# A change to a kernel

A Trainium2 kernel in raw Bass. Each change is traced through the code before it is run; then its result is given, and at the end why.

## The inputs

From the reference program:

~~~python
D_MODEL = 1024
BATCH = 1
SEQ = 256
DEPTH = 2
D_CONV = D_MODEL
CONV_GROUPS = 8
SHORT_CONV_K = 3
D_RNN = D_MODEL
RNN_HEADS = 4
RNN_HEAD_DIM = D_RNN // RNN_HEADS
RNN_CONV_K = 4
LRU_C = 8.0
N_BRANCH = 2
D_FF = 2816
D_IN = 3 * D_CONV + 2 * D_RNN + N_BRANCH * D_MODEL
SPLITS = (D_CONV, 2 * D_CONV, 3 * D_CONV, 3 * D_CONV + D_RNN, 3 * D_CONV + 2 * D_RNN)
ALPHA = (2.0 * DEPTH) ** 0.25
BETA = (8.0 * DEPTH) ** -0.25
LN_EPS = 1e-5
DEPTH_2 = 1
CHUNK = 64
QBLK = 128
EPS = 1e-6
REC_HEADS = 4
REC_DK = 128
REC_DV = 128
REC_W = REC_HEADS * REC_DV
ATT_HEADS = 8
ATT_DH = 64
ATT_W = ATT_HEADS * ATT_DH
IDX_HEADS = 8
IDX_DIM = 64
TOPK_MAX = 256
NUM_BUCKETS = 32
MAX_DISTANCE = 128
N_GROUPS = 4
EXPERTS_PER_GROUP = 4
N_EXPERTS = N_GROUPS * EXPERTS_PER_GROUP
TOP_K_EXPERTS = 2
D_EXPERT = 512
MIX_W = REC_W + ATT_W
D_IN_2 = int(sum(IN_SIZES))
IN_OFFSETS = tuple(int(o) for o in np.cumsum(IN_SIZES)[:-1])
_drawn_inputs = setup_inputs
def setup_inputs(seed=0):
    out = dict(first_inputs(seed))
    for name, value in second_inputs(seed + 1).items():
        if name != "x":
            out[name + "_2"] = value
    return out
def setup_inputs(seed=0):
    import zlib
    import numpy as np
    out = dict(_drawn_inputs(seed))
    spreads = {}
    factors = {'b_merge': 2.964,
     'rg_b': 6.037,
     'norm1_g_2': 3.137,
     'norm2_g_2': 8.0,
     'lb_logits_2': 8.0,
     'rec_out_g_2': 8.0,
     'q_norm_g_2': 8.0,
     'k_norm_g_2': 8.0,
     'idx_k_norm_g_2': 3.952,
     'idx_k_norm_b_2': 4.735,
     'attn_out_g_2': 8.0,
     'b_rg_2': 8.0,
     'b_re_2': 42.444}
    for name, (base, spread) in spreads.items():
        noise = np.random.default_rng([zlib.crc32(name.encode()), seed]).standard_normal(out[name].shape)
        drawn = base * np.exp(spread * noise) if base else spread * noise
        out[name] = __import__('jax').numpy.asarray(drawn.astype(out[name].dtype))
    for name, factor in factors.items():
        out[name] = (out[name] * factor).astype(out[name].dtype)
    return out
~~~

## The kernel

This version passes the check below. Parts that the changes do not touch are left out, as marked.

~~~python
from contextlib import ExitStack
import numpy as np
import concourse.bass as bass
from concourse import mybir
F32 = mybir.dt.float32
F32R = mybir.dt.float32r
U8 = mybir.dt.uint8
U32 = mybir.dt.uint32
I32 = mybir.dt.int32
ALU = mybir.AluOpType
ACT = mybir.ActivationFunctionType
AX_X = mybir.AxisListType.X
AX_XY = mybir.AxisListType.XY
P = 128
T = 256
TT = T // P
D = 1024
KD = D // P
DEPTH = 2
D_FF = 2816
FFN_STEPS = D_FF // 256
HEADS = 4
# ... lines 23 to 33 left out
UNITS_LAYER = OFF_FFN2 + UNITS_FFN
# ... lines 35 to 38 left out
OFF_WOUT2 = 16
UNITS_2 = 20
UNITS = DEPTH * UNITS_LAYER + UNITS_2
# ... lines 42 to 79 left out
GATHER_BANKS = [(5, 6, 7), (2, 3, 4)]
# ... lines 81 to 83 left out
V_SC, V_RC, V_RCB, V_BM, V_RGB, V_A, NVEC = 0, 3, 7, 8, 10, 12, 13
# ... lines 85 to 88 left out
BANK_USES = [len(PROJ_UNITS[b::4]) for b in range(4)]
MERGE = [(kind, q) for kind in ("conv", "rnn", "wo") for q in range(4)]
ADA_PIECES = 12
# ... lines 92 to 99 stand in the diff
A_HEADS = 8
A_DH = 64
LEVELS = 8
# ... lines 103 to 126 left out
    for before, (g, u, _) in zip(steps, steps[1:]):
# ... lines 128 to 158 left out
def at(base_round, offset):
    return base_round + offset // RING, offset % RING
def build(nc, t, out):
    ctx = ExitStack()
    with ctx:
        def sb(name, shape, dt=F32, scope=ctx):
            return scope.enter_context(nc.sbuf_tensor(name, shape, dt))
# ... lines 166 to 171 left out
        xT = sb("xT", [P, KD, 2, T], F32R)
        xThi, xTlo = (xT[:, :, part, :] for part in range(2))
# ... lines 174 to 176 left out
        zero_w = sb("zero_w", [P, P], F32R)
# ... lines 178 to 188 left out
        eps = sb("eps", [P, 2])
# ... lines 190 to 197 left out
        def bank(b, a=0, e=512):
            return ps[:, b * 512 + a:b * 512 + e]
        def banks(b, n):
            return ps[:, b * 512:(b + n) * 512]
        def halves(b, n=1):
            return banks(b, n).rearrange("p (c t) -> p c t", t=T)
# ... lines 204 to 206 left out
        def xT_banks(i):
            return banks(2 * i, 2).rearrange("p (k t) -> p k t", t=P)
# ... lines 209 to 242 left out
        gate = sb("gate", [P, TT, 512], F32, b2)
        qk = sb("qk", [P, TT, 1024], F32, b2)
        av = sb("av", [P, TT, 512], F32, b2)
        iqT = sb("iqT", [P, 4, T], F32, b2)
        ikT = sb("ikT", [P, T], F32, b2)
        ikd = sb("ikd", [P, TT, P], F32, b2)
        cat = sb("cat", [P, TT, D], F32, b2)
        outg = sb("outg", [P, 1024], F32, b2)
        qkg = sb("qkg", [P, 4, A_DH], F32, b2)
        small = sb("small", [P, KD, 72], F32, b2)
        iw = sb("iw", [P, TT, 8], F32, b2)
        nrm = sb("nrm", [P, 4, 32], F32, b2)
# ... lines 255 to 258 left out
        spares = nrm[:, 0, 4:7]
        rec_scope = ExitStack()
        levels = sb("levels", [P, LEVELS, P], U8, rec_scope)
        qT = sb("qT", [P, HEADS, T], F32, rec_scope)
        fT = sb("fT", [P, HEADS, T], F32, rec_scope)
        kT = sb("kT", [P, HEADS, T], F32, rec_scope)
# ... lines 265 to 270 stand in the diff
        att_scope = ExitStack()
        score = sb("score", [P, 2, T], F32, att_scope)
        hank = sb("hank", [P, A_HEADS, T], F32, att_scope)
        qkT = sb("qkT", [P, 8, T], F32, att_scope)
        lg = sb("lg", [P, A_HEADS, T], F32, att_scope)
# ... lines 276 to 278 left out
        pT = qk[:, :, :].rearrange("p k (h t) -> p k h t", h=A_HEADS)
# ... lines 280 to 293 left out
        before = sort2[:, 0:8, :].rearrange("p a b -> p (a b)")
# ... lines 295 to 361 left out
        used = sem("used")
# ... lines 363 to 383 left out
        x_done = sem("x_done")
        xT_ps = sem("xT_ps")
        xThi_done = sem("xThi_done")
        xTlo_done = sem("xTlo_done")
# ... lines 388 to 409 left out
        ada_used = sem("ada_used")
        ev = {name: sem(name) for name in (
# ... lines 412 to 418 stand in the diff
            "rw_hi rw_split routeT_ps routeT route_ps rexp_in rexp2_in rexp2 "
            "tables_in h2_hi h2_lo picked rank_ps sorted begins xcur slots weighed oneh0 ucopy silT "
# ... lines 421 to 425 left out
        BASE = ROUND_2
        N_H1, N_CAT, N_H2 = 3 * DEPTH, 3 * DEPTH + 1, 3 * DEPTH + 2
        EVAC_HOLD = 4
        FFN_LAST = ((DEPTH - 1) * UNITS_LAYER + OFF_FFN2) // RING
        hilo = [xTlo[:, :, :].bitcast(F32), xThi[:, :, :].bitcast(F32)]
        SPAN = [P, T]
        def by_half(m, h):
# ... lines 433 to 439 stand in the diff
            return used, UNITS + n
        def expert_hi_done(p):
            return hi_done, UNITS + p + 1
# ... lines 443 to 447 left out
        def unit_split(eng, p):
            eng.wait_ge(lo_done, RING + UNITS + p + 1)
# ... lines 450 to 456 left out
        def pos(h):
            return h % 2 * 4 + h // 2
        def spans(i):
            return banks(4 - 4 * i, 2 + 2 * i).rearrange("p (h s) -> p h s", s=SPAN[i])
        def prob_banks(i):
            return banks(4 - 4 * i, 2 + 2 * i)
# ... lines 463 to 467 left out
        def sp_block2(sp):
            for p in range(6 * EXPERTS):
# ... lines 470 to 476 left out
                elif p == 5:
                    sp.wait_ge(x_done, 4 * N_H2 + 4)
# ... lines 479 to 487 left out
                src = t["experts"][bass.ds(e * 6 + j, 1), :, :]
                sp.dma_start(raws[p % RAWS], src.rearrange("o p n -> p (o n)")).then_inc(expert_loaded(p)[0], 16)
            for half in range(2):
                for i in range(TT):
                    cs = slice(512 * half, 512 * half + 512)
                    sp.wait_ge(ev["final"], 2 * half + i + 1)
                    sp.dma_start(out[0, i * P:(i + 1) * P, cs], x[:, i, cs]).then_inc(out_done, 16)
            sp.wait_ge(out_done, 16 * 2 * TT)
        def pool_block2(pool):
            pool.wait_ge(rows_free, 3 * DEPTH + 1)
            loads = [(amat[:, :, :], t["c_levels"]), (flip[:, :], t["c_flip"]),
# ... lines 499 to 506 stand in the diff
            pool.wait_ge(ev["h1_free"], 1)
            pool.dma_start(lnrow[:, 0, :], t["norm2_g_2"].partition_broadcast(P)).then_inc(ev["gain2_in"], 16)
# ... lines 509 to 515 stand in the diff
            pool.wait_ge(ev["rec_scaled"], 1)
            nc.gpsimd.tensor_tensor(cat[:, :, 0:512], cat[:, :, 0:512], gate[:, :, :], ALU.mult).then_inc(x_done, 2)
            pool.wait_ge(x_done, 4 * N_CAT + 4)
            pool.dma_start(rw[:, :, 0:4], t["w_rg_2"].rearrange("o (k p) n -> p (o k) n", p=P)).then_inc(ev["router_in"], 16)
            pool.dma_start(rw[:, :, 4:20], t["w_re_2"].rearrange("o (k p) n -> p (o k) n", p=P)).then_inc(ev["router_in"], 16)
            pool.dma_start(rbias[:, 0:4], t["b_rg_2"].partition_broadcast(P)).then_inc(ev["router_in"], 16)
            pool.dma_start(rbias[:, 4:20], t["b_re_2"].partition_broadcast(P)).then_inc(ev["router_in"], 16)
            pool.dma_start(before[:, :], t["c_before"]).then_inc(ev["tables_in"], 16)
            pool.dma_start(iota[:, :], t["c_iota"].partition_broadcast(P)).then_inc(ev["tables_in"], 16)
            pool.dma_start(sorts[:, :, :].rearrange("p a e -> p (a e)"),
                           t["c_sort"].partition_broadcast(P)).then_inc(ev["tables_in"], 16)
# ... lines 527 to 531 left out
            pool.dma_start(t["yd"][FAR_SLOT:FAR_SLOT + 1, :].rearrange("o (p c) -> (o p) c", c=P),
                           zero_w[0:KD, :].bitcast(F32)).then_inc(ev["zero_row"], 16)
# ... lines 534 to 544 left out
        def pe_block2(pe, cols_unit, tokens_unit, rows_unit, high_products, low_products, keep_busy, weights_ready):
# ... lines 546 to 571 left out
            def first_in_unit():
# ... lines 573 to 579 left out
                pe.wait_ge(xTlo_done, 4 * N_H1 + 4)
                for tile in range(2):
                    last = low_products(at(BASE, 0)[1], tile, range(KD), outs[tile], tile == 1)
                last.then_inc(used, 1)
            def level(n):
                pe.wait_ge(ev["lvl_ready"], n + 1)
# ... lines 586 to 591 left out
                for head in range(HEADS):
                    if n == LEVELS:
                        last = mm(bank(b, head * P, (head + 1) * P), k[:, head, 0:P], q[:, head, P:T], start=True, stop=True)
                        continue
                    for i in range(TT):
                        c = (head * 2 + i) * P
# ... lines 598 to 610 stand in the diff
                if u == 3:
                    pe.wait_ge(ev["mod"], 2)
                    pe.wait_ge(ev["table_in"], 32)
                    mm(ps[0:A_HEADS, 5 * 512:5 * 512 + HANK], table[:, HANK:], table[:, 0:HANK], start=True,
                       stop=True).then_inc(ev["rel_ps"], 1)
                    pe.wait_ge(ev["block2_in"], 16 * BLOCK2_LOADS)
                    for i in range(TT):
                        for k in range(KD):
                            for part in range(2):
                                last = mm(bank(6 + i, 0, 72), hilo[part][:, k, i * P:(i + 1) * P], small[:, k, :],
                                          start=k == 0 and part == 0, stop=k == KD - 1 and part == 1)
                    last.then_inc(ev["ik_ps"], 1)
                if 5 <= u < 5 + LEVELS + 1:
                    level(u - 5)
                if u == 5 + LEVELS:
# ... lines 626 to 664 stand in the diff
                    c = (4 * half + k) * P
                    last = nc.tensor.transpose(turned(b)[:, k, :], cat[:, i, c:c + P], eye[:, :])
                last.then_inc(xT_ps, 1)
            def wout(q):
                rows_unit(*at(BASE, OFF_WOUT2 + q), xThi[:, 2 * q:2 * q + 2], xTlo[:, 2 * q:2 * q + 2], q == 0, False)
            def wout_part(q, i, n, ks=range(2)):
                rnd, slot = at(BASE, OFF_WOUT2 + q)
                weights_ready(rnd, slot)
                for k in ks:
                    h, lo = (m[:, 2 * q + k, i * P:(i + 1) * P] for m in (xThi, xTlo))
                    cs = slice(k * D + n * 512, k * D + n * 512 + 512)
# ... lines 676 to 688 left out
            def weigh(i, heads):
                for h in heads:
                    for kb in range(i + 1):
                        head = h % 4 * 2 + h // 4
# ... lines 693 to 713 stand in the diff
            wout_part(1, 0, 1)
            pe.wait_ge(ev["lg1"], 2)
            for q in range(4):
                turn_probs(1, range(2 * q, 2 * q + 2))
                ins = wout_part(1, 1, q // 2, [q % 2])
            ins.then_inc(used, 1)
            pe.wait_ge(ev["pT1"], 1)
            weigh(1, range(0, 4))
            pe.wait_ge(x_done, 4 * N_CAT + 3)
# ... lines 723 to 726 left out
            pe.wait_ge(xTlo_done, 4 * N_CAT + 3)
# ... lines 728 to 730 left out
            pe.wait_ge(x_done, 4 * N_CAT + 4)
# ... lines 732 to 767 left out
            def gather(c, group):
                q, pair, part = 8 * c + group, group // 2, group % 2
# ... lines 770 to 907 left out
        def act_block2(act, turn, split_xT, silu, hid_hi):
            act_fn = nc.scalar.activation
            def modulation(r, b, count):
                act.wait_ge(ev["mod_ps"], count)
                act_fn(mod[:, 2048 * r:2048 * r + 2048], banks(b, 4), ACT.Copy).then_inc(ev["mod"], 1)
            modulation(2, 0, 1)
            for i in range(TT):
                act.wait_ge(ev["ss1"], i + 1)
                act_fn(cat[:, i, :], x[:, i, :], ACT.Square, accum_out=xsq[:, i, 0:1]).then_inc(ev["std1"], 1)
            act.wait_ge(ev["std1"], TT)
            act_fn(std[:, :, 0], xsq[:, :, 0], ACT.Sqrt, bias=eps[:, 1:2], scale=1.0 / D).then_inc(ev["std1"], 1)
            turn(FFN_LAST, UNITS_FFN - 1)
            for j, (i, b, _) in enumerate(H1_PIECES):
                ks, sl = slice(4 * b, 4 * b + 4), slice(i * P, (i + 1) * P)
                act.wait_ge(x_done, 4 * N_H1 + j + 1)
                act_fn(xThi[:, ks, sl], h1T[:, ks, sl], ACT.Copy).then_inc(xThi_done, 1)
            modulation(1, 4, 2)
# ... lines 925 to 932 stand in the diff
                if u < 2:
                    ins = act_fn(qT[:, 2 * c:2 * c + 2, :], src, ACT.Silu)
                elif u < 4:
                    ins = act_fn(fT[:, 2 * c:2 * c + 2, :], src, ACT.Tanh, scale=0.5)
# ... lines 937 to 940 left out
                elif u < 12:
                    o = (u - 8) * T
                    act_fn(qk[:, :, o:o + T], src, ACT.Copy)
                    if u == 8:
                        act.wait_ge(ev["rel_out"], 16)
# ... lines 946 to 953 stand in the diff
                if u == 3:
                    act.wait_ge(ev["rel_ps"], 1)
                    act_fn(relv, ps[0:A_HEADS, 5 * 512:5 * 512 + HANK], ACT.Copy).then_inc(ev["rel"], 1)
                    act.wait_ge(ev["rel"], 1)
                    act.dma_start(t["scratch"], relv).then_inc(ev["rel_out"], 16)
                elif u == 4:
                    act.wait_ge(ev["ik_mv"], 1)
                    act_fn(std[:, :, 0], mv[:, :, 1], ACT.Sqrt, bias=eps[:, 1:2]).then_inc(ev["ik_std"], 1)
# ... lines 962 to 989 stand in the diff
                act_fn(xThi[:, 4 * half:4 * half + 4, i * P:(i + 1) * P], turned(b), ACT.Copy).then_inc(xThi_done, 1)
            def exps(i):
                act.wait_ge(ev[f"lg{i}"], 1)
                for h in range(A_HEADS):
                    c = A_HEADS * i + h
                    if (i, h) == (1, A_HEADS // 2):
                        act.wait_ge(ev["lg1"], 2)
                    ins = act_fn(logits(i)[:, h, :], logits(i)[:, h, :], ACT.Exp, bias=soft[:, 0, c:c + 1],
                                 accum_out=soft[:, 1, c:c + 1])
                    if i == 1:
                        ins.then_inc(ev["exp1"], 1)
# ... lines 1001 to 1023 stand in the diff
            act.wait_ge(ev["att_ss"], 2)
            act_fn(nrm[:, 1, 24:32], nrm[:, 0, 24:32], ACT.Sqrt, bias=eps[:, 1:2]).then_inc(ev["att_std"], 1)
            cat_hi(3)
            def stream_squares(i, a, b):
                act_fn(asum[:, a:b], x[:, i, a:b], ACT.Square, accum_out=xsq[:, i, a // 512:a // 512 + 1]).then_inc(ev["ss2"], 1)
# ... lines 1029 to 1031 left out
            act_fn(std[:, 0, :], xsq[:, 0, 0:1], ACT.Sqrt, bias=eps[:, 1:2], scale=1.0 / D).then_inc(ev["std2"], 1)
            def expert_hi(p):
                if p < RING:
                    act.wait_ge(used, UNITS - (UNITS - 1 - p) % RING)
# ... lines 1036 to 1038 left out
                act_fn(splits[p % SPLITS][0], raws[p % RAWS], ACT.Copy).then_inc(hi_done, 1)
# ... lines 1040 to 1060 left out
            def select(c, pair):
                q = 8 * c + 2 * pair
                act.wait_ge(xT_ps, XT_DONE + q + 1)
                src = bank(GATHER_BANKS[c][q % 8 % 3]).rearrange("p (k t) -> p k t", k=2)
# ... lines 1065 to 1120 left out
            for q in range(EXPERTS + 1):
# ... lines 1122 to 1142 left out
                if q == EXPERTS:
                    act.wait_ge(ev["weighed"], 1)
                    unit_split(act, expert_unit(EXPERTS - 2, 4))
                    for i in range(TT):
                        act.wait_ge(back[i], 32)
                        act_fn(raw[:, 2, i * D:(i + 1) * D], raw[:, i, 0:D], ACT.Identity,
                               scale=rt[:, i, 33:34]).then_inc(ev["first_w"], 1)
# ... lines 1150 to 1154 left out
        def dve_block2(dve, pieces, turn, split_xT, hid_lo, refine):
# ... lines 1156 to 1158 left out
            def head_norms(count, n):
                v.tensor_scalar(nrm[:, 3, 0:count], nrm[:, 0, 0:count], 1.0 / n, RMS_EPS, ALU.mult, ALU.add)
                dve.drain()
                refine(nrm[:, 2, 0:count], nrm[:, 1, 0:count], nrm[:, 3, 0:count], newt[:, 0:count])
# ... lines 1163 to 1175 left out
            def h1_columns():
# ... lines 1177 to 1182 left out
                for j, (i, b, bank_no) in enumerate(H1_PIECES):
# ... lines 1184 to 1187 left out
                    ins.then_inc(x_done, 1)
                for j, (i, b, _) in enumerate(H1_PIECES):
                    ks, sl = slice(4 * b, 4 * b + 4), slice(i * P, (i + 1) * P)
                    dve.wait_ge(xThi_done, 4 * N_H1 + j + 1)
                    v.tensor_tensor(xTlo[:, ks, sl], h1T[:, ks, sl], xThi[:, ks, sl].bitcast(F32),
                                    ALU.subtract).then_inc(xTlo_done, 1)
# ... lines 1194 to 1197 left out
            for o in (UNITS_FFN - 2, UNITS_FFN - 1):
                turn(FFN_LAST, o)
            for m, val in ((suf, 1.0), (qdT, 0.0), (kdT, 0.0)):
# ... lines 1201 to 1207 stand in the diff
            dve.drain()
            def select(n):
                b = 4 + 2 * (n % 2)
                v.copy_predicated(amat[:, :, :], levels[:, n:n + 1, :].to_broadcast([P, 2 * HEADS, P]),
                                  banks(b, 2).rearrange("p (m t) -> p m t", t=P))
            def decays(n):
# ... lines 1214 to 1218 left out
                if n == LEVELS:
                    v.memset(tick[:, :], 0.0).then_inc(ev["lvl_ready"], 1)
                    return
                shape = [P, f.shape[1], h]
                v.tensor_tensor(s[:, :, 0, :], s[:, :, 0, :], f[:, :, 1, h - 1:h].to_broadcast(shape),
                                ALU.mult).then_inc(ev["lvl_ready"], 1)
# ... lines 1225 to 1231 stand in the diff
                    dve.wait_ge(ev["ik_ps"], 1)
                    for i in range(TT):
                        v.bn_stats(stats[:, i, 0, :], bank(6 + i, 0, A_DH))
                        v.tensor_scalar(iw[:, i, :], bank(6 + i, A_DH, 72), float(np.float32(A_HEADS ** -0.5)),
# ... lines 1236 to 1240 left out
                if n == 0:
                    dve.wait_ge(ev["evac"], 4)
# ... lines 1243 to 1249 left out
                    ins.then_inc(ev["lvl_ready"], 1)
# ... lines 1251 to 1262 left out
                    for i in range(TT):
                        v.tensor_tensor(ikd[:, i, 0:A_DH], ikd[:, i, 0:A_DH], qkg[:, 3, :], ALU.add)
                    dve.drain()
                    v.tensor_copy(ikd[:, :, A_DH:], ikd[:, :, 0:A_DH]).then_inc(ev["ik_norm"], 1)
                elif 0 < n <= LEVELS:
# ... lines 1268 to 1299 stand in the diff
                v.tensor_scalar(sc, rl[:, 0, :], iw[:, i, 0:1], None, ALU.mult)
                dve.drain()
# ... lines 1302 to 1315 stand in the diff
                    dve.drain()
                v.tensor_scalar(sc, sc, -(BIG + TAKEN) / 2, -1.0e30, ALU.is_gt, ALU.mult)
                dve.drain()
            def mask(i):
                dve.wait_ge(ev[f"lg{i}_ps"], 1)
                n = SPAN[i]
                step = A_HEADS // (i + 1)
                for h in range(0, A_HEADS, step):
                    hs, cs = slice(h, h + step), slice(A_HEADS * i + h, A_HEADS * i + h + step)
                    v.tensor_tensor(logits(i)[:, hs, :], spans(i)[:, hs, :],
                                    score[:, i:i + 1, 0:n].to_broadcast([P, step, n]), ALU.add)
                    dve.drain()
                    v.tensor_reduce(soft[:, 2, cs], logits(i)[:, hs, :], AX_X, ALU.max)
                    dve.drain()
                    v.tensor_scalar(soft[:, 0, cs], soft[:, 2, cs], -1.0, None, ALU.mult).then_inc(ev[f"lg{i}"], 1)
            def cat_lo(j):
                half, i, b = CAT_TURNS[j]
                dve.wait_ge(xThi_done, 4 * N_CAT + j + 1)
                ks, sl = slice(4 * half, 4 * half + 4), slice(i * P, (i + 1) * P)
                v.tensor_tensor(xTlo[:, ks, sl], turned(b), xThi[:, ks, sl].bitcast(F32), ALU.subtract).then_inc(xTlo_done, 1)
            def shares(i):
                cs = slice(A_HEADS * i, A_HEADS * i + A_HEADS)
                if i == 0:
                    dve.wait_ge(ev["exp0"], 1)
                else:
                    dve.wait_ge(ev["exp1"], A_HEADS)
# ... lines 1342 to 1347 left out
            def mean_square(i):
                ns, cs = slice(16 + 8 * i, 24 + 8 * i), slice(A_HEADS * i, A_HEADS * i + A_HEADS)
                v.scalar_tensor_tensor(nrm[:, 0, ns], nrm[:, 0, ns], 1.0 / A_DH, soft[:, 0, cs], ALU.mult,
                                       ALU.mult).then_inc(ev["att_ss"], 1)
            def first_mean_square():
                shares(0)
                head_squares(0)
                dve.drain()
# ... lines 1356 to 1371 stand in the diff
                dve.wait_ge(ev["att_std"], i + 1)
                refine(nrm[:, 2, ns], nrm[:, 1, ns], nrm[:, 3, ns], newt[:, 0:8])
                v.tensor_tensor(nrm[:, 2, ns], nrm[:, 2, ns], soft[:, 2, cs], ALU.mult)
                dve.drain()
            def att_rows(i):
# ... lines 1377 to 1383 left out
                v.tensor_tensor(cat[:, i, 512:], cat[:, i, 512:], outg[:, 512:], ALU.mult).then_inc(x_done, 1)
# ... lines 1385 to 1387 left out
            for kb in range(2):
                ins = v.tensor_copy(pT[:, kb, 0:4].rearrange("p h t -> p (h t)"), bank(2 * kb))
            ins.then_inc(ev["pT1"], 1)
# ... lines 1391 to 1396 stand in the diff
            head_squares(1)
            dve.drain()
            mean_square(1)
# ... lines 1400 to 1407 left out
            def stream_part(i, a, b):
                cs = slice(a, b)
                v.tensor_tensor(cat[:, i, cs], banks(4 + 2 * i, 2)[:, cs], row(mod, 2)[:, cs], ALU.mult)
                dve.drain()
                v.tensor_tensor(x[:, i, cs], x[:, i, cs], cat[:, i, cs], ALU.add).then_inc(ev["x2"], 1)
# ... lines 1413 to 1492 left out
            def h2_lo(half):
                cs = slice(512 * half, 512 * half + 512)
# ... lines 1495 to 1606 left out
            def select(c, pair):
                q = 8 * c + 2 * pair + 1
                dve.wait_ge(xT_ps, XT_DONE + q + 1)
                src = bank(GATHER_BANKS[c][q % 8 % 3]).rearrange("p (k t) -> p k t", k=2)
# ... lines 1611 to 1642 left out
            def near_sum(i, half):
                dve.wait_ge(ev["first_w"], i + 1)
                cs = slice(512 * half, 512 * half + 512)
# ... lines 1646 to 1744 left out
            for half in range(2):
                cs = slice(512 * half, 512 * half + 512)
# ... lines 1747 to 1773 left out
        def _(pool):
            for l in range(DEPTH):
                for v, name, n in ((V_SC, "sc_w", 3), (V_RC, "rc_w", 4), (V_RCB, "rc_b", 1), (V_BM, "b_merge", 2),
                                   (V_RGB, "rg_b", 2), (V_A, "a_param", 1)):
                    src = t[name][l:l + 1]
                    src = src.rearrange("o g (k c) -> (o g k) c", c=P) if len(src.shape) == 3 \
# ... lines 1780 to 1805 left out
        def _(pe):
# ... lines 1807 to 1883 left out
            def tokens_unit(rnd, slot, xh, xl, b):
                weights_ready(rnd, slot)
                for i in range(TT):
                    o = bank(b, i * T, (i + 1) * T)
                    for k in range(KD):
                        wh, wl = whi[:, slot, k * 256:(k + 1) * 256], wlo[:, slot, k * 256:(k + 1) * 256]
                        h, lo = xh[:, k, i * P:(i + 1) * P], xl[:, k, i * P:(i + 1) * P]
                        nc.tensor.matmul(o, h, wh, start=k == 0, stop=False)
                        nc.tensor.matmul(o, h, wl, start=False, stop=False)
                        last = nc.tensor.matmul(o, lo, wh, start=False, stop=k == KD - 1)
                last.then_inc(used, 1)
# ... lines 1895 to 1911 left out
            def last_rows(units, parts, before, third_first):
                def part(j, bank_no):
# ... lines 1914 to 2055 left out
        def _(act):
# ... lines 2057 to 2062 left out
            def turn(base, o):
                split(*at(base, o + RING))
# ... lines 2065 to 2075 left out
            def rest_of(u, base, o):
                act.wait_ge(used, unit_no(*at(base, o)) + 1)
                src = banks(2 * u, 2).rearrange("p (c part t) -> p c part t", part=2, t=T)[:, :, 1, :]
# ... lines 2079 to 2119 left out
            for l in range(DEPTH):
# ... lines 2121 to 2125 left out
                with act.Fori(0, 2) as hf:
# ... lines 2127 to 2130 left out
                    for u, (name, a) in enumerate(HALF):
                        turn(base, u)
                        if name == "gates":
                            for c in range(4):
                                act_fn(tt_[:, c, :], halves(4, 4)[:, 4 + c, :], ACT.Tanh, bias=now[:, V_RGB + 1, c:c + 1],
                                       scale=0.5)
                            act.drain()
                            for c in range(4):
                                ins = act_fn(tt_[:, c, :], tt_[:, c, :], ACT.Tanh, bias=now[:, V_A, c:c + 1],
                                             scale=now[:, V_A, c:c + 1])
# ... lines 2141 to 2215 left out
            def turn(base, o):
                split(*at(base, o + RING))
# ... lines 2218 to 2587 left out
~~~

## The check

Each version is built for the chip and then run in the instruction-level simulator with its race detector on. The run must end, and the outputs must be finite and agree with the reference within bounds. A version can fail by a data race, a semaphore race, a deadlock, NaN or inf, wrong values, a read of memory that it has not written, or a refusal by the build. The simulator fills memory that was never written with NaN and refuses most reads of bytes that still belong to an earlier tile.

## Change 1, to the kernel above

~~~diff
--- before.py
+++ after.py
@@ -92,8 +92,8 @@
 ADA_STEPS = {0: (None, None), 1: (0, None), 2: (1, None), 3: (2, 3), 4: (4, None), 5: (5, 6), 6: (7, None), 7: (8, 9),
              8: (10, None), 9: (11, None), 10: (None, None)}
 NCONST = 6 * DEPTH + 3
-IN2_COLS = [0, 256, 512, 768, 1536, 1792, 1024, 1280, 2048, 2304, 2560, 2816, 3072, 3328, 3584, 3840]
-BLOCK2_LOADS = 9
+IN2_COLS = [0, 256, 512, 768, 1536, 1792, 1024, 1280, 2048, 2304, 2560, 2816, 3584, 3840, 3072, 3328]
+BLOCK2_LOADS = 11
 TOPK = 64
 BIG = 3.0e38
 TAKEN = 3.3e38
@@ -265,6 +265,7 @@
         suf = sb("suf", [P, HEADS, T], F32, rec_scope)
         qdT = sb("qdT", [P, HEADS, T], F32, rec_scope)
         kdT = sb("kdT", [P, HEADS, T], F32, rec_scope)
+        sb("below_amat", [P, 256], F32, rec_scope)
         amat = sb("amat", [P, 2 * HEADS, P], F32, rec_scope)
         across = sb("across", [P, HEADS, P], F32, rec_scope)
         rec_scope.close()
@@ -412,7 +413,7 @@
             "mod_ps mod "
             "block2_in gain2_in table_in hank_in router_in rel_out "
             "ss1 std1 diag x2 ss2 std2 half2 h1_free "
-            "evac lvl_ready lvl_ps rec_in recv_ps rec_sq rec_ss rec_std "
+            "evac lvl_ready lvl_ps rec_in recv_ps rec_ss rec_std "
             "ik_ps ik_mv ik_std ik_norm ikT_ps ikT qk_ss qk_std qk_norm qkT_ps qkT "
             "rel_ps rel sc0_ps sc1_ps relu0 relu1 lg0_ps lg1_ps lg0 lg1 exp0 exp1 lg_ps0 lg_ps1 "
             "rec_norm rec_scaled pT0 pT1 pT1_b av0_ps av1_ps att_sq att_ss att_std "
@@ -433,7 +434,7 @@
             return m[:, :, :].rearrange("p a t -> p (a t)").rearrange("p (b two s) -> p b two s", two=2, s=h)
         def row(m, n):
             return m[:, n * D:(n + 1) * D]
-        AV_BANK = [6, 0]
+        AV_BANK = [4, 0]
         FFN_DONE = DEPTH * 2 * FFN_STEPS
         XT_DONE = 4 * (N_H2 + 1)
         def expert_used(n):
@@ -499,8 +500,9 @@
                      (outg[:, 0:512], t["rec_out_g_2"].partition_broadcast(P)),
                      (outg[:, 512:], t["attn_out_g_2"].partition_broadcast(P)),
                      (small[:, :, :], t["w_in_2"].rearrange("o (k p) n -> p (o k) n", p=P)[:, :, 4096:4168])]
-            loads += [(qkg[:, n, :], t[name].partition_broadcast(P)) for n, name in
-                      enumerate(("q_norm_g_2", "k_norm_g_2", "idx_k_norm_g_2", "idx_k_norm_b_2"))]
+            loads += [(qkg[:, 2 + n, :], t[name].partition_broadcast(P)) for n, name in enumerate(("idx_k_norm_g_2", "idx_k_norm_b_2"))]
+            loads += [(qkg[h * A_DH:h * A_DH + A_DH, n, 0:1], t[name].rearrange("o c -> c o"))
+                      for n, name in enumerate(("q_norm_g_2", "k_norm_g_2")) for h in range(2)]
             assert len(loads) == BLOCK2_LOADS
             for dst, src in loads:
                 pool.dma_start(dst, src).then_inc(ev["block2_in"], 16)
@@ -509,7 +511,7 @@
             pool.dma_start(table[:, 0:HANK], t["c_onehot"]).then_inc(ev["table_in"], 16)
             pool.dma_start(table[:, HANK:], t["rel_bias_2"]).then_inc(ev["table_in"], 16)
             pool.wait_ge(ev["rel_out"], 16)
-            pool.wait_ge(ev["rec_in"], 1)
+            pool.wait_ge(ev["lvl_ready"], LEVELS + 1)
             sc = t["scratch"]
             pool.dma_start(hank[:, :, :], bass.AP(tensor=sc.tensor, offset=sc.offset, ap=[[1, P], [HANK, A_HEADS], [1, T]])
                            ).then_inc(ev["hank_in"], 16)
@@ -598,13 +600,13 @@
                         sl = slice(i * P, (i + 1) * P)
                         last = mm(banks(b, 2)[:, c:c + P], k[:, head, sl], q[:, head, sl], start=True, stop=True)
                 last.then_inc(ev["lvl_ps"], 1)
-            for u in range(16):
+            for u in range(14):
                 if u >= EVAC_HOLD:
                     pe.wait_ge(ev["evac"], u - EVAC_HOLD + 1)
                 b = u % EVAC_HOLD
                 if u == 0:
                     first_in_unit()
-                elif u < 4 or u >= 14:
+                elif u < 4 or u >= 12:
                     cols_unit(*at(BASE, u), xThi, xTlo, [bank(b, 0, T), bank(b, T)])
                 else:
                     tokens_unit(*at(BASE, u), xThi, xTlo, b)
@@ -626,39 +628,47 @@
                     for i in range(TT):
                         last = nc.tensor.transpose(bank(5, i * P, (i + 1) * P), ikd[:, i, :], eye[:, :])
                     last.then_inc(ev["ikT_ps"], 1)
+            def head_rows(h):
+                return slice(64 * (h % 2), 64 * (h % 2) + 64)
             pe.wait_ge(ev["rec_in"], 1)
+            pe.wait_ge(ev["ikT"], 1)
+            pe.wait_ge(ev["evac"], 14)
+            for i in range(TT):
+                for h in range(A_HEADS):
+                    last = mm(spans(i)[:, pos(h), :], iqT[head_rows(h), h // 2, i * P:(i + 1) * P],
+                              ikT[head_rows(h), 0:SPAN[i]], start=True, stop=True)
+                last.then_inc(ev[f"sc{i}_ps"], 1)
             for head in range(HEADS):
                 hs = slice(head * P, (head + 1) * P)
                 mm(bank(6)[:, hs], amat[:, 2 * head, :], vtok[:, 0, hs], start=True, stop=True)
                 mm(bank(7)[:, hs], amat[:, 2 * head + 1, :], vtok[:, 1, hs], start=True, stop=False)
                 last = mm(bank(7)[:, hs], across[:, head, :], vtok[:, 0, hs], start=False, stop=True)
             last.then_inc(ev["recv_ps"], 1)
-            def head_rows(h):
-                return slice(64 * (h % 2), 64 * (h % 2) + 64)
-            pe.wait_ge(ev["ikT"], 1)
-            pe.wait_ge(ev["evac"], 16)
-            for i in range(TT):
-                for h in range(A_HEADS):
-                    last = mm(spans(i)[:, pos(h), :], iqT[head_rows(h), h // 2, i * P:(i + 1) * P],
-                              ikT[head_rows(h), 0:SPAN[i]], start=True, stop=True)
-                last.then_inc(ev[f"sc{i}_ps"], 1)
             LAST_IN_BANK = [[max(h for h in range(A_HEADS) if pos(h) * SPAN[i] // 512 == b) for b in range(2 + 2 * i)]
                             for i in range(TT)]
             def bias(i):
-                pe.wait_ge(ev[f"relu{i}"], 1)
                 for b in range(2 + 2 * i):
-                    mm(bank(4 - 4 * i + b), zero_w[:, :], xT[:, 0].rearrange("p a t -> p (a t)"), start=True, stop=False)
+                    mm(bank(4 - 4 * i + b), zero_w[:, :], zero_w[:, :].unsqueeze(1).to_broadcast([P, 4, P]), start=True, stop=False)
                 for h in range(A_HEADS):
                     mm(spans(i)[:, pos(h), :], flip[:, :], hank[:, h, T - SPAN[i]:T], start=False, stop=False)
-            pe.wait_ge(ev["hank_in"], 16)
-            bias(0)
+            pe.wait_ge(ev["relu1"], 1)
             pe.wait_ge(ev["qk_norm"], 1)
-            pe.wait_ge(ev["relu1"], 1)
             for i in range(TT):
                 for k in range(8):
                     last = nc.tensor.transpose(xT_banks(i)[:, k, :], qk[:, i, k * P:(k + 1) * P], eye[:, :])
             last.then_inc(ev["qkT_ps"], 1)
+            pe.wait_ge(ev["relu0"], 1)
+            pe.wait_ge(ev["hank_in"], 16)
+            bias(0)
             pe.wait_ge(ev["qkT"], 1)
+            def attend(i):
+                for h in range(A_HEADS):
+                    last = mm(spans(i)[:, pos(h), :], qkT[head_rows(h), h // 2, i * P:(i + 1) * P],
+                              qkT[head_rows(h), 4 + h // 2, 0:SPAN[i]], start=False, stop=h in LAST_IN_BANK[i])
+                last.then_inc(ev[f"lg{i}_ps"], 1)
+            attend(0)
+            for u in range(2):
+                tokens_unit(*at(BASE, 14 + u), xThi, xTlo, u)
             def turn_cat(j):
                 half, i, b = CAT_TURNS[j]
                 for k in range(4):
@@ -693,21 +703,17 @@
                         last = mm(bank(AV_BANK[i], h * A_DH, (h + 1) * A_DH), pT[:, kb, h, :],
                                   av[:, kb, head * A_DH:(head + 1) * A_DH], start=kb == 0, stop=kb == i)
                 return last
-            for i in range(TT):
-                for h in range(A_HEADS):
-                    last = mm(spans(i)[:, pos(h), :], qkT[head_rows(h), h // 2, i * P:(i + 1) * P],
-                              qkT[head_rows(h), 4 + h // 2, 0:SPAN[i]], start=False, stop=h in LAST_IN_BANK[i])
-                last.then_inc(ev[f"lg{i}_ps"], 1)
-                if i == 0:
-                    bias(1)
-                    pe.wait_ge(x_done, 4 * N_CAT + 2)
-                    turn_cat(0)
-                    turn_cat(1)
             pe.wait_ge(ev["exp0"], 1)
             turn_probs(0, range(A_HEADS))
-            pe.wait_ge(xTlo_done, 4 * N_CAT + 2)
+            pe.wait_ge(ev["evac"], 16)
+            bias(1)
+            attend(1)
+            pe.wait_ge(x_done, 4 * N_CAT + 2)
+            turn_cat(0)
+            turn_cat(1)
             pe.wait_ge(ev["pT0"], 1)
             weigh(0, range(A_HEADS)).then_inc(ev["av0_ps"], 1)
+            pe.wait_ge(xTlo_done, 4 * N_CAT + 2)
             pe.wait_ge(ev["att_sq"], 1)
             wout(0)
             wout_part(1, 0, 0)
@@ -925,8 +931,11 @@
             def root(dst, src, count, n, event):
                 act_fn(nrm[:, dst, 0:count], nrm[:, src, 0:count], ACT.Sqrt, bias=eps[:, 1:2],
                        scale=1.0 / n).then_inc(ev[event], 1)
-            for u in range(16):
-                turn(BASE, u)
+            for u in range(14):
+                if u < 13:
+                    turn(BASE, u)
+                else:
+                    act.wait_ge(used, UNITS - UNITS_2 + u + 1)
                 src = halves(u % EVAC_HOLD)
                 c = u % 2
                 cs = slice(c * T, (c + 1) * T)
@@ -946,8 +955,6 @@
                     elif u > 9:
                         act.wait_ge(ev["qk_ss"], u - 9)
                     ins = act_fn(squares[:, u % 2, :].rearrange("p (i c) -> p i c", i=TT), src, ACT.Square)
-                elif u < 14:
-                    ins = act_fn(av[:, :, cs], src, ACT.Copy)
                 else:
                     ins = act_fn(iqT[:, 2 * c:2 * c + 2, :], src, ACT.Copy)
                 ins.then_inc(ev["evac"], 1)
@@ -962,28 +969,41 @@
                 elif u == 12:
                     act.wait_ge(ev["qk_ss"], 4)
                     root(1, 0, 32, A_DH, "qk_std")
-                elif u == 14:
-                    act.wait_ge(ev["ikT_ps"], 1)
-                    act_fn(ikT[:, :], bank(5, 0, T), ACT.Copy).then_inc(ev["ikT"], 1)
-            act.wait_ge(ev["recv_ps"], 1)
-            act_fn(cat[:, :, 512:], banks(6, 2).rearrange("p (i c) -> p i c", i=TT), ACT.Square).then_inc(ev["rec_sq"], 1)
+            act.wait_ge(ev["lvl_ps"], LEVELS + 1)
+            act_fn(across[:, :, :].rearrange("p a t -> p (a t)"), bank(4 + 2 * (LEVELS % 2)), ACT.Copy).then_inc(ev["rec_in"], 1)
+            act.wait_ge(ev["ikT_ps"], 1)
+            act_fn(ikT[:, :], bank(5, 0, T), ACT.Copy).then_inc(ev["ikT"], 1)
             for i in range(TT):
                 act.wait_ge(ev[f"sc{i}_ps"], 1)
                 act_fn(logits(i), spans(i), ACT.Relu).then_inc(ev[f"relu{i}"], 1)
-                if i == 0:
-                    act.wait_ge(ev["rec_ss"], 1)
-                    root(1, 0, 8, P, "rec_std")
+            def rec_squares(i):
+                for h in range(HEADS):
+                    c = HEADS * i + h
+                    act_fn(cat[:, i, 512 + h * P:512 + (h + 1) * P], bank(6 + i, h * P, (h + 1) * P), ACT.Square,
+                           accum_out=nrm[:, 0, c:c + 1]).then_inc(ev["rec_ss"], 1)
+            act.wait_ge(ev["recv_ps"], 1)
+            rec_squares(0)
             act.wait_ge(ev["qkT_ps"], 1)
             for i in range(TT):
-                ins = act_fn(qkT[:, :, i * P:(i + 1) * P], xT_banks(i), ACT.Copy)
+                for part in range(2):
+                    ins = act_fn(qkT[:, 4 * part:4 * part + 4, i * P:(i + 1) * P], xT_banks(i)[:, 4 * part:4 * part + 4], ACT.Copy,
+                                 scale=qkg[:, part, 0:1])
             ins.then_inc(ev["qkT"], 1)
-            act.wait_ge(ev["rec_norm"], 1)
-            for i in range(TT):
-                for h in range(HEADS):
-                    c = HEADS * i + h
-                    ins = act_fn(cat[:, i, h * P:(h + 1) * P], bank(6 + i, h * P, (h + 1) * P), ACT.Identity,
-                                 scale=nrm[:, 2, c:c + 1])
-            ins.then_inc(ev["rec_scaled"], 1)
+            rec_squares(1)
+            act.wait_ge(ev["rec_ss"], TT * HEADS)
+            root(1, 0, 8, P, "rec_std")
+            turn(BASE, 13)
+            def attention_values(u):
+                act.wait_ge(used, UNITS - UNITS_2 + u + 1)
+                act_fn(av[:, :, (u - 14) * T:(u - 13) * T], halves(u - 14), ACT.Copy).then_inc(ev["evac"], 1)
+            def scale_rec():
+                act.wait_ge(ev["rec_norm"], 1)
+                for i in range(TT):
+                    for h in range(HEADS):
+                        c = HEADS * i + h
+                        ins = act_fn(cat[:, i, h * P:(h + 1) * P], bank(6 + i, h * P, (h + 1) * P), ACT.Identity,
+                                     scale=nrm[:, 2, c:c + 1])
+                ins.then_inc(ev["rec_scaled"], 1)
             def cat_hi(j):
                 half, i, b = CAT_TURNS[j]
                 act.wait_ge(xT_ps, 4 * N_CAT + j + 1)
@@ -1001,23 +1021,26 @@
                 if i == 0:
                     ins.then_inc(ev["exp0"], 1)
             act_fn(spare[:, :], eps[:, 0:1], ACT.Exp)
+            exps(0)
+            attention_values(14)
+            scale_rec()
+            attention_values(15)
+            act.wait_ge(ev["lg_ps0"], 1)
+            act_fn(pT[:, 0:1].rearrange("p k h t -> p (k h t)"), prob_banks(0), ACT.Copy).then_inc(ev["pT0"], 1)
             cat_hi(0)
             cat_hi(1)
-            exps(0)
-            act.wait_ge(ev["lg_ps0"], 1)
-            act_fn(pT[:, 0:1].rearrange("p k h t -> p (k h t)"), prob_banks(0), ACT.Copy).then_inc(ev["pT0"], 1)
+            turn(BASE, 14)
+            turn(BASE, 15)
             act.wait_ge(ev["av0_ps"], 1)
             act_fn(araw[:, :], bank(AV_BANK[0]), ACT.Copy)
             act_fn(asq[:, 0, :], bank(AV_BANK[0]), ACT.Square).then_inc(ev["att_sq"], 1)
+            exps(1)
+            turn(BASE, OFF_WOUT2)
             act_fn(spares[:, 0:1], eps[:, 0:1], ACT.Sqrt)
             act.wait_ge(ev["att_ss"], 1)
             act_fn(nrm[:, 1, 16:24], nrm[:, 0, 16:24], ACT.Sqrt, bias=eps[:, 1:2]).then_inc(ev["att_std"], 1)
-            act_fn(spares[:, 1:2], eps[:, 0:1], ACT.Exp)
-            turn(BASE, OFF_WOUT2)
-            exps(1)
             act.wait_ge(ev["lg_ps1"], 4)
             act_fn(pT[:, 0, 4:8].rearrange("p h t -> p (h t)"), bank(1), ACT.Copy).then_inc(ev["pT1_b"], 1)
-            act_fn(spares[:, 2:3], eps[:, 0:1], ACT.Sqrt)
             cat_hi(2)
             act.wait_ge(ev["av1_ps"], 1)
             act_fn(asq[:, 1, :], bank(AV_BANK[1]), ACT.Square).then_inc(ev["att_sq"], 1)
@@ -1201,7 +1224,7 @@
                 v.memset(m[:, :, :], val)
             v.tensor_scalar(lbt[:, 3, :], lbt[:, 1, :], -1.0, None, ALU.mult)
             dve.wait_ge(ev["block2_in"], 16 * BLOCK2_LOADS)
-            v.tensor_scalar(qkg[:, 0, :], qkg[:, 0, :], A_DH ** -0.5, None, ALU.mult)
+            v.tensor_scalar(qkg[:, 0, 0:1], qkg[:, 0, 0:1], A_DH ** -0.5, None, ALU.mult)
             v.tensor_copy(levels[:, :, :], amat[:, :, :])
             dve.drain()
             v.memset(amat[:, :, :], 0.0)
@@ -1225,7 +1248,7 @@
                 dve.drain()
                 v.tensor_tensor(f[:, :, 1, :], f[:, :, 1, :], f[:, :, 0, h - 1:h].to_broadcast(shape), ALU.mult)
                 dve.drain()
-            for u in range(16):
+            for u in range(13):
                 turn(BASE, u)
                 n = u - 4
                 if u == 3:
@@ -1268,32 +1291,18 @@
                     dve.wait_ge(ev["lvl_ps"], n)
                     select(n - 1)
                     decays(n)
+                if u == 6:
+                    dve.wait_ge(ev["evac"], 6)
+                    v.tensor_tensor(gate[:, :, :], gate[:, :, :], outg[:, 0:512].unsqueeze(1).to_broadcast([P, TT, 512]), ALU.mult)
                 if 8 <= u < 12:
                     dve.wait_ge(ev["evac"], u + 1)
                     sums = nrm[:, 0, 0:32].rearrange("p (i m) -> p i m", i=TT)[:, :, 4 * (u - 8):4 * (u - 8) + 4]
                     v.tensor_reduce(sums, squares[:, u % 2, :].rearrange("p (i m c) -> p i m c", i=TT, c=A_DH), AX_X,
                                     ALU.add).then_inc(ev["qk_ss"], 1)
-                elif u == 13:
-                    dve.wait_ge(ev["qk_std"], 1)
-                    head_norms(32, A_DH)
-                    qkf = qk[:, :, :].rearrange("p i c -> p (i c)").rearrange("p (m c) -> p m c", c=A_DH)
-                    v.tensor_tensor(qkf, qkf, nrm[:, 2, 0:32].unsqueeze(2).to_broadcast([P, 32, A_DH]), ALU.mult)
-                elif u == 14:
-                    dve.wait_ge(ev["lvl_ps"], LEVELS + 1)
-                    v.tensor_copy(across[:, :, :].rearrange("p a t -> p (a t)"),
-                                  bank(4 + 2 * (LEVELS % 2))).then_inc(ev["rec_in"], 1)
-                    dve.drain()
-                    for i in range(TT):
-                        for half in range(2):
-                            part = qkf[:, 16 * i + 8 * half:16 * i + 8 * half + 8, :]
-                            ins = v.tensor_tensor(part, part, qkg[:, half:half + 1, :].to_broadcast([P, A_HEADS, A_DH]),
-                                                  ALU.mult)
-                    ins.then_inc(ev["qk_norm"], 1)
-                    for i in range(TT):
-                        v.tensor_tensor(gate[:, i, :], gate[:, i, :], outg[:, 0:512], ALU.mult)
-            dve.wait_ge(ev["rec_sq"], 1)
-            v.tensor_reduce(nrm[:, 0, 0:8].rearrange("p (i m) -> p i m", i=TT),
-                            cat[:, :, 512:].rearrange("p i (m c) -> p i m c", c=P), AX_X, ALU.add).then_inc(ev["rec_ss"], 1)
+            dve.wait_ge(ev["qk_std"], 1)
+            head_norms(32, A_DH)
+            qkf = qk[:, :, :].rearrange("p i c -> p (i c)").rearrange("p (m c) -> p m c", c=A_DH)
+            v.tensor_tensor(qkf, qkf, nrm[:, 2, 0:32].unsqueeze(2).to_broadcast([P, 32, A_DH]), ALU.mult).then_inc(ev["qk_norm"], 1)
             def head_sums(i):
                 rl, sc = logits(i), score[:, i, 0:SPAN[i]]
                 dve.wait_ge(ev[f"relu{i}"], 1)
@@ -1302,14 +1311,12 @@
                 for h in range(1, A_HEADS):
                     v.scalar_tensor_tensor(sc, rl[:, pos(h), :], iw[:, i, h:h + 1], sc, ALU.mult, ALU.add)
                     dve.drain()
-            def choose(i, between=None):
+            def choose(i):
                 n = SPAN[i]
                 sc = score[:, i, 0:n]
                 v.memset(score[0:64, i, n - 64:n], -BIG)
                 dve.drain()
                 for n8 in range(TOPK // 8):
-                    if between and n8 == 6:
-                        between()
                     v.max(top8[:, :], sc)
                     dve.drain()
                     v.match_replace(out=sc, in_to_replace=top8[:, :], in_values=sc, imm_value=-TAKEN)
@@ -1356,16 +1363,19 @@
                 mean_square(0)
                 dve.drain()
             head_sums(0)
+            choose(0)
+            mask(0)
+            turn(BASE, 13)
             dve.wait_ge(ev["rec_std"], 1)
             head_norms(8, P)
             v.memset(tick[:, :], 0.0).then_inc(ev["rec_norm"], 1)
-            choose(0)
-            mask(0)
             head_sums(1)
+            choose(1)
             cat_lo(0)
             cat_lo(1)
-            choose(1, first_mean_square)
             mask(1)
+            turn(BASE, 14)
+            first_mean_square()
             def att_scale(i):
                 ns, cs = slice(16 + 8 * i, 24 + 8 * i), slice(A_HEADS * i, A_HEADS * i + A_HEADS)
                 v.tensor_scalar(nrm[:, 3, ns], nrm[:, 0, ns], RMS_EPS, None, ALU.add)
@@ -1391,6 +1401,7 @@
             att_rows(0)
             dve.wait_ge(ev["lg_ps1"], 4)
             v.tensor_copy(pT[:, 1, 4:8].rearrange("p h t -> p (h t)"), bank(3)).then_inc(ev["pT1"], 1)
+            turn(BASE, 15)
             shares(1)
             turn(BASE, OFF_WOUT2)
             cat_lo(2)
~~~

### Trace

1. Hunks in order.
- `IN2_COLS`: units 12, 13 become 3584, 3840; units 14, 15 become 3072, 3328. `BLOCK2_LOADS` goes from 9 to 11.
- `below_amat`, 1024 B per partition, in `rec_scope`.
- `rec_sq` is dropped; `AV_BANK[0]` moves from 6 to 4.
- Pool: q and k gains load as columns into `qkg[.., n, 0:1]`; the hank DMA waits `lvl_ready` 9 instead of `rec_in`.
- PE: 14 units in the loop; scores before the recurrence product; `bias` multiplies `zero_w` by itself; units 14 and 15 follow `attend(0)`; `attend(1)` and `turn_cat` move.
- ACT: unit 13 is read without a turn; ACT copies `across`; `rec_squares` accumulates into `nrm[:, 0, 0:8]`; q and k gains become `scale`; values, exps and turns are reordered.
- DVE: gain on one column; the loop stops at u=12; gate scaled at u=6; `head_norms(32)` follows the loop; turns 13, 14, 15 move.

2. Loads. Five stay (amat, flip, two outg, small), two index gains and 2×2 gain columns give 11, matching the constant and the assert. Columns fill partitions 0–63 and 64–127 of `qkg[:, 0, 0:1]` and `qkg[:, 1, 0:1]`. After the transpose, partition is 64·(h%2)+d, so the gain depends on d as it should. Tiles 0–3 are q, 4–7 are k, matching `part`. The DVE scaling by `A_DH ** -0.5` precedes `qk_norm`, then PE, then `qkT_ps`, before ACT reads it. Closed.

3. Does the pad place `amat` safely? `rec_scope` runs levels 0–1024, qT to 5120, fT to 9216, kT to 13312, suf to 17408, qdT to 21504, kdT to 25600, pad to 26624, amat to 30720, across to 32768. `att_scope` runs score 0–2048, hank to 10240, qkT to 18432, lg to 26624. So lg ends exactly where amat begins, which lets ReLU fill lg before the recurrence product reads amat. The place of `logits(0)` is left out.

4. Hank's earlier start overlaps qT, fT and the first KiB of kT. `lvl_ready` 9 comes from `decays(8)`, after `dve.wait_ge(ev["lvl_ps"], n)` with n=8, so levels 0–7 have been read. Level 8 reads `k[:, head, 0:P]` and `q[:, head, P:T]`; the assignment of k and q is left out. The zeroed qdT and kdT at 17408–25600 are not under hank. No fault is shown.

5. PE loop. Units 12 and 13 use banks 0 and 1 after evac 9 and 10. At u=13, `level(8)` uses bank 4 and the ikT transposes use bank 5. ACT copies bank 4 to `across`, then bank 5 to ikT. PE waits `rec_in`, `ikT` and evac 14, then writes score banks 4–5 and 0–3. Recurrence banks 6–7 were last read in `select(7)`, before `lvl_ready` 9. Closed.

6. Units 14 and 15 write banks 0 and 1 after `qkT`, which follows ACT's reads of banks 0–3. `bias(1)` waits evac 16. `weigh(0)` writes bank 4 after `pT0`, when ACT has read banks 4–5; `att_sq` then protects bank 4 before `wout(0)`. `turn_cat` waits x_done 2, which follows `rec_scaled`. These close. The reworked `bias` gives a flat 512-column output a [P, 4, P] operand; the element counts agree. The Trainium skill does not say whether the builder compares dimensions, so some risk of a refusal remains.

7. Turns. `turn(BASE, OFF_WOUT2)` was the last turn of 20 units, which fits a ring of three. Units 14 and 15 then come from turns 11 and 12, done in both loops. Unit 16 comes from turn 13, on ACT after `rec_std` and on DVE after `mask(0)`; PE needs it only at `wout(0)`. ACT's `exps(0)` follows `mask(0)` on DVE, which needs `attend(0)` only. DVE's turn 13 needs ACT's, which precedes `exps(0)`. DVE's `choose(1)` needs `relu1`; `cat_lo(0)` needs `cat_hi(0)`, which needs `turn_cat` and `attend(1)`. No cycle appears in the printed waits.

8. Gate at u=6: `dve.wait_ge(ev["evac"], 6)` covers units 0–5; by then ACT has begun turn 6, after evac 6. The printed columns put the gate at units 4 and 5. The pool multiply waits `rec_scaled`, which depends on `rec_norm` from DVE after its drains. Closed.

9. `nrm` row 0. It holds the 32 sums of squares for q and k: DVE writes `nrm[:, 0, 0:32]` at u=8 to 11. ACT's `root(1, 0, 32, A_DH, "qk_std")` reads it at u=12. DVE then runs `dve.wait_ge(ev["qk_std"], 1)` and `head_norms(32, A_DH)`, whose first line is `v.tensor_scalar(nrm[:, 3, 0:count], nrm[:, 0, 0:count], 1.0 / n, ...)`: a read of columns 0–31. ACT's new `rec_squares(0)` has `accum_out=nrm[:, 0, c:c + 1]` for c=0 to 3. Must the DVE read finish before that write?

10. ACT's waits before it are: used for unit 13, `lvl_ps` 9, `ikT_ps`, `sc0_ps`, `sc1_ps`, `recv_ps`. All of these come from PE. PE's latest DVE dependency up to `recv_ps` is `lvl_ready` 9 at `level(8)`, raised by the tick memset in `decays(8)`, in DVE's trip u=12. `head_norms(32)` is after that trip in DVE's program. `ik_norm` comes from an earlier trip, and unit 13's weights come from turn 10, earlier too. PE waits `qk_norm` only after `recv_ps` has been raised.

11. So no chain runs from the DVE read to the ACT write. The Trainium skill's architecture page says the engines run in parallel and synchronize only through semaphores. In the old order `rec_in` was raised by DVE at u=14, after `head_norms(32)` at u=13, so `recv_ps` carried the order; moving the `across` copy to ACT removed it. `rec_squares(1)` is safe, since it follows `qkT_ps`, hence `qk_norm`. Only columns 0–3 are exposed.

12. Could timing save it? DVE needs only a few instructions after `lvl_ready` 9, while ACT needs level 8, copies, scores and ReLUs, so the values would usually be right. A race detector judges by ordering, and the missing edge exists on every schedule.

13. Weighing. The memory plan, banks and turns hold on the printed lines; the broadcast operand in `bias` carries a small refusal risk. The first certain fault is the write-after-read on `nrm[:, 0, 0:4]` between ACT's `rec_squares(0)` and DVE's `head_norms(32)`. The forecast is a data race reported there.

Verdict before the run: it fails with a data race (chance of passing: 8 in 100).

### Result

The version failed with a data race.

~~~text
RaceCondition: Single-core race (core 0)
WRITE(nrm) without proper synchronization with prior op READ(nrm) which is DVE instruction #1097, but this WRITE is only synchronized with DVE instructions through #1096.
Prior Instruction I-15278 : DVE TensorScalarPtr wait:S[qk_std]>=1 out=[dt.float32@nrm_set+96:[[128, 128], [1, 32]]] in=[dt.float32@nrm_set:[[128, 128], [1, 32]], 0.015625, 0.000001] op0=AluOpType.mult reverse0=False op1=AluOpType.add reverse1=False apply_transpose=False is_tensor_scalar_addr=False is_scalar_tensor_tensor=False is_tensor_tensor_scan=False negate_second_output=False 
Current Instruction I-12419 : ACT Activation wait:S[recv_ps]>=1 out=[dt.float32@cat_set+512:[[2048, 128], [1, 128]], dt.float32@nrm_set:[[128, 128], [1, 1]]] in=[dt.float32@ps_set+3072:[[4096, 128], [1, 128]], 0, 1, 0] func=ActivationFunctionType.Square  update:S[rec_ss]++1
~~~

## Trying a fix

Steps 9 to 11 found this race. READ(nrm) is DVE #1097, the first `tensor_scalar` of `head_norms(32, A_DH)`; the WRITE is I-12419, `rec_squares(0)`, ordered only through #1096. ACT needs an order after that read; `qk_norm`, raised after it, supplies one.

~~~diff
--- before.py
+++ after.py
@@ -983,4 +983,5 @@
                            accum_out=nrm[:, 0, c:c + 1]).then_inc(ev["rec_ss"], 1)
             act.wait_ge(ev["recv_ps"], 1)
+            act.wait_ge(ev["qk_norm"], 1)
             rec_squares(0)
             act.wait_ge(ev["qkT_ps"], 1)
~~~

DVE raises `qk_norm` after `head_norms(32, A_DH)`, so all its reads of `nrm` precede the accumulator writes. DVE needs only `qk_std` on the way there, which ACT raises in its unit loop, before the new wait; no cycle arises. No count changes. The build has passed, so the broadcast operand in `bias` is accepted. The remaining risk is a later fault in the reordered turns, banks or left-out lines that this stop hid. Chance of passing: 77 in 100.

The patched version passed the check.

The run confirms the added wait, and with it the rest of the change in the simulator; the patched version was not run on a chip. It cures the race with somewhat more order than the first `tensor_scalar` needs: `qk_norm` follows the refinement and the multiply of `qkf` too, so `rec_squares(0)` can no longer overlap those. `rec_squares(1)` already followed `qk_norm` through `qkT_ps`. That DVE needs only `qk_std` on the way to `qk_norm` rests on the body of `refine`, which is left out; the run met no deadlock there.

## Why change 1 failed

The rule that a write needs an ordering after an earlier read comes from the message. Before the change two things protected the sums: the `rec_in` edge of step 11, and that their overwriter was DVE's own reduce, after its own `head_norms(32)` and drains.

On a chip nothing printed orders the pair in the failing version either, so an early Square could replace q sums; whether timing would expose it is not run.

The trace in hindsight. The forecast was right, and steps 9 to 11 decided it. Step 2 speaks of two index gains, but `idx_k_norm_b_2` is a bias, which DVE adds. Step 7 says that `mask(0)` needs `attend(0)` only; it also reads the scores that `head_sums(0)` makes after `relu0`, which ACT raises before `exps(0)`, so no cycle follows. Step 10 lists only ACT's waits after its `root` at u=12; that `root` waits `qk_ss` 4, which DVE raises at u=11, before the read, so the conclusion stands.

The patched version keeps every other part of the change, so step 6's doubt over the four-by-128 operand in `bias` is settled: the build accepts it.

Steps 3, 4, 7, 8 and 10 leaned on left-out lines: the place of `logits(0)`, the assignment of k and q, the ring of three, the gate evacuation and the full branch in which `ik_norm` is raised. Step 12's remark that values would usually be right is a timing guess, not run.

To carry over. When a write to a reused buffer, or the instruction that signals a hand-over, moves from one engine to another, list the earlier reads and writes of the buffer, those on the writer's own engine included. Check that a semaphore raised after them reaches the writer, directly or through a chain of waits, or, for those on the writer's own engine, that an explicit drain stands between.
